# A change to a kernel

A Trainium2 kernel in Tile for eight cores. Each change is traced through the code before it is run; then its result is given, and at the end why.

## The inputs

From the reference program:

~~~python
D_MODEL = 1024
BATCH = 1
SEQ = 512
DEPTH = 2
HEAD_DIM = 64
HEADS_PER_GROUP = 4
GROUP_WIDTH = HEADS_PER_GROUP * HEAD_DIM
N_MIXERS = 4
D_MIX = N_MIXERS * GROUP_WIDTH
MLA_Q_RANK = 192
MLA_KV_RANK = 128
MLA_NOPE_DIM = HEAD_DIM
MLA_ROPE_DIM = 32
MLA_V_DIM = HEAD_DIM
ROPE_THETA = 10000.0
Q_BLOCK = 128
MOBA_BLOCK = 256
MOBA_TOPK = 3
MOBA_Q_CHUNK = 32
CONV_WIDTH = 31
NUM_BUCKETS = 32
MAX_DISTANCE = 1024
NORM_EPS = 1e-6
COLS_MLA = MLA_Q_RANK + MLA_KV_RANK + MLA_ROPE_DIM
COLS_SB = 3 * GROUP_WIDTH
COLS_MOBA = 3 * GROUP_WIDTH
COLS_CONV = 2 * GROUP_WIDTH
COLS_GATE = D_MIX
D_IN_PROJ = COLS_MLA + COLS_SB + COLS_MOBA + COLS_CONV + COLS_GATE
SPLITS = [COLS_MLA, COLS_MLA + COLS_SB, COLS_MLA + COLS_SB + COLS_MOBA,
          COLS_MLA + COLS_SB + COLS_MOBA + COLS_CONV]
kernel_name = "hymba_mla_stickbreak_moba_conformer"
_drawn_inputs = setup_float32
def setup_float32(seed: int = 0) -> dict:
    key = jax.random.key(0)
    ks = jax.random.split(key, 16)
    f32 = jnp.float32
    def nrm(k, shape, fan_in):
        return jax.random.normal(k, shape, f32) * (fan_in ** -0.5)
    def gain(k, shape):
        return 1.0 + 0.05 * jax.random.normal(k, shape, f32)
    return {
        "x": jax.random.normal(ks[0], (BATCH, SEQ, D_MODEL), f32),
        "pre_norm_g": gain(ks[1], (DEPTH, D_MODEL)),
        "w_in": nrm(ks[2], (DEPTH, D_MODEL, D_IN_PROJ), D_MODEL),
        "mla_q_norm_g": gain(ks[3], (DEPTH, MLA_Q_RANK)),
        "mla_w_uq": nrm(ks[4], (DEPTH, MLA_Q_RANK, HEADS_PER_GROUP * (MLA_NOPE_DIM + MLA_ROPE_DIM)), MLA_Q_RANK),
        "mla_kv_norm_g": gain(ks[5], (DEPTH, MLA_KV_RANK)),
        "mla_w_ukv": nrm(ks[6], (DEPTH, MLA_KV_RANK, HEADS_PER_GROUP * (MLA_NOPE_DIM + MLA_V_DIM)), MLA_KV_RANK),
        "rel_bias": 0.2 * jax.random.normal(ks[7], (NUM_BUCKETS, HEADS_PER_GROUP), f32),
        "conv_dw_w": nrm(ks[8], (DEPTH, CONV_WIDTH, GROUP_WIDTH), CONV_WIDTH),
        "conv_dw_b": 0.02 * jax.random.normal(ks[9], (DEPTH, GROUP_WIDTH), f32),
        "conv_ln_g": gain(ks[10], (DEPTH, GROUP_WIDTH)),
        "conv_ln_b": 0.02 * jax.random.normal(ks[11], (DEPTH, GROUP_WIDTH), f32),
        "conv_pw_w": nrm(ks[12], (DEPTH, GROUP_WIDTH, GROUP_WIDTH), GROUP_WIDTH),
        "conv_pw_b": 0.02 * jax.random.normal(ks[13], (DEPTH, GROUP_WIDTH), f32),
        "w_out": nrm(ks[14], (DEPTH, D_MIX, D_MODEL), D_MIX),
        "post_norm_g": gain(ks[15], (DEPTH, D_MODEL)),
    }
def setup_float32(seed=0):
    import zlib
    import numpy as np
    out = dict(_drawn_inputs(seed))
    spreads = {}
    factors = {'mla_q_norm_g': 6.989,
     'mla_kv_norm_g': 3.938,
     'conv_ln_b': 3.807,
     'conv_dw_b': 2.779,
     'conv_pw_b': 3.793}
    for name, (base, spread) in spreads.items():
        noise = np.random.default_rng([zlib.crc32(name.encode()), seed]).standard_normal(out[name].shape)
        drawn = base * np.exp(spread * noise) if base else spread * noise
        out[name] = __import__('jax').numpy.asarray(drawn.astype(out[name].dtype))
    for name, factor in factors.items():
        out[name] = (out[name] * factor).astype(out[name].dtype)
    return out
def setup_inputs():
    return {k: jnp.asarray(v).astype(jnp.bfloat16) for k, v in setup_float32(0).items()}
~~~

## The kernel

This version passes the check below. Parts that the changes do not touch are left out, as marked.

~~~python
import contextlib
import math
import numpy as np
import concourse.bass as bass
from concourse import mybir
BF = mybir.dt.bfloat16
F32 = mybir.dt.float32
F32R = mybir.dt.float32r
ACT = mybir.ActivationFunctionType
OP = mybir.AluOpType
AX = mybir.AxisListType
GROUPS = [list(range(8))]
EPS = 1e-6
WARM0 = 7
NEG = -30000.0
BUCKET_STARTS = [1, 2, 3, 4, 5, 6, 7, 8, 9, 10, 11, 12, 13, 14, 15, 16,
                 21, 27, 35, 46, 59, 77, 99, 128, 166, 216, 280, 363, 470]
def input_shard_spec():
    return {"x": (None, ("core_a", "core_b", "hbm"), None)}
def bf16_array(a):
    import ml_dtypes
    return np.asarray(a, np.float32).astype(ml_dtypes.bfloat16)
def constants():
    p = np.arange(128)
    ident = np.eye(128)
# ... lines 26 to 28 left out
    pair = ((p[:, None] % 64) == (p[None, :] % 64)).astype(np.float32) / 1024.0
# ... lines 30 to 41 left out
    cf = np.zeros((8, 128, 320), np.float32)
# ... lines 43 to 58 left out
def kernel(tc, ins, outs):
# ... lines 60 to 65 left out
    bvec = nc.dram_tensor("bias_vec", [4096], BF)
# ... lines 67 to 69 left out
    thf = tpid % 2
    w_in, w_out = ins["w_in"], ins["w_out"]
    with tc.sbuf_pool(name="sb", bufs=1) as sb, \
            tc.psum_pool(name="ps", bufs=1) as pp, contextlib.ExitStack() as stack:
        def st(name, shape, dt=BF):
            return sb.tile(shape, dt, name=name)
        def tmp(name, shape, dt=BF):
            return sb.tile(shape, dt, name=name, tag=name)
        def bank(b, dt=F32):
            return pp.tile([128, 512 if dt == F32 else 1024], dt, name=f"bank{b}", tag=f"b{b}")
        def order(inst, after, sync=True):
            cls = mybir.DependencyClass.Sync if sync else mybir.DependencyClass.NoSync
            tc.add_manual_dep(inst.ins, after.ins.name,
                              mybir.DependencyInfo(cls, mybir.DependencyReason.DATA), reason="order")
        def load(out, in_, after=None, eng=None):
            d = (eng or nc.sync).dma_start(out=out, in_=in_)
            if after is not None:
                order(d, after)
            return d
        class InOrder:
            def __init__(self, eng):
                self.eng, self.last = eng, None
# ... lines 92 to 96 left out
            def __getattr__(self, name):
                call = getattr(self.eng, name)
                return lambda *a, **k: self.follow(call(*a, **k))
        pe, pool, vec, act = (InOrder(e) for e in (nc.tensor, nc.gpsimd, nc.vector, nc.scalar))
        xb = st("xb", [128, 512])
        for half in range(2):
# ... lines 103 to 105 left out
        ident, pair_b = ip[:, 0:128], ip[:, 128:256]
# ... lines 107 to 113 left out
        cf = st("cf", [128, 320], F32)
        junkw = st("junkw", [128, 512])
        pool.memset(junkw[:], 0.0)
        pair = st("pair", [128, 128], F32)
        vec.tensor_copy(pair[:], pair_b)
        def warm(n):
            w = bank(7)
            for _ in range(n):
                pe.matmul(w[:], junkw[:, 0:128], junkw[:], start=True, stop=True)
        warm(WARM0)
        gpre = st("gpre", [128, 2, 512])
        gpost = st("gpost", [128, 2, 512])
        def load_gain(t, src, l, after=None):
            for half in range(2):
                a = src[l:l + 1, 512 * half:512 * half + 512]
                load(out=t[64 * half:64 * half + 64, l], in_=bass.AP(
                    tensor=a.tensor, offset=a.offset, ap=[[0, 64], [1, 512]]), after=after)
# ... lines 131 to 133 left out
        oh = sb.tile([33, 1024], BF, name="oh", tag="yn")
# ... lines 135 to 142 left out
        def wi(l):
            return w_in[l].rearrange("(c p) n -> p c n", p=128)
        def load_wm(l, after=None):
            wm = wms[l]
            load(out=wm[:, :, 0:352], in_=wi(l)[:, :, 0:352], after=after)
        def swap_wm(l):
            wm = wms[l]
            pool.tensor_copy(wm[:, :, 352:368], wm[:, :, 336:352])
            pool.tensor_copy(wm[:, :, 368:384], wm[:, :, 320:336])
        def load_qkv(l, i, after=None):
            for m in range(2):
                d = load(out=wqkvs[l][:, :, i, m, :],
                         in_=wi(l)[:, :, bass.ds(352 + 768 * m + 256 * i + sh * 64, 64)], after=after)
            return d
        def load_wc(l, after=None):
            for i in range(2):
                d = load(out=wcs[l][:, :, i, :], in_=wi(l)[:, :, bass.ds(1888 + 256 * i + spid * 32, 32)],
                         after=after)
            return d
        def load_wg(l, after=None):
            for m in range(3):
                load(out=wghs[l][:, :, m], in_=wi(l)[:, :, bass.ds(2400 + 256 * m + sh * 64, 64)], after=after)
        def load_wgc(l, after=None):
            load(out=wgcs[l][:], in_=wi(l)[:, :, 3168:3424], after=after)
        def load_wo(l, after=None):
            load(out=wos[l][:, 4:8, :], in_=w_out[l][512:1024].rearrange("(c p) n -> p c n", p=128),
                 after=after)
            for m in range(2):
                d = load(out=wos[l][64 * m:64 * m + 64, 0:4, :],
                         in_=w_out[l][256 * m:256 * m + 256].rearrange("(h d) n -> d h n", d=64),
                         after=after)
            return d
# ... lines 175 to 191 left out
        bv = sb.tile([4, 1024], BF, name="bv", tag="ge")
        hank = st("hank", [128, 2, 512])
        lnp = st("lnp", [128, 2, 2, 2])
        lnpf = st("lnpf", [128, 2, 2, 2], F32)
        wpw = st("wpw", [128, 2, 2, 256])
        pwb = st("pwb", [128, 2, 2])
        def bias_table():
            for i in range(2):
                ps = bank(5 + i)
                pe.matmul(ps[0:4, :], relb[:], oh[:, 512 * i:512 * i + 512], start=True, stop=True)
                (vec.tensor_copy if i else act.copy)(bv[:, 512 * i:512 * i + 512], ps[0:4, :])
        def store_bias(after):
            d = load(out=bvec[:].rearrange("(h n) -> h n", h=4), in_=bv[:])
            order(d, after, sync=False)
        def load_hank():
            for pb in range(4):
                a = bvec[bass.ds(sh * 1024 + 32 + 64 * pb - 32 * shf, 1)]
                load(out=hank[32 * pb:32 * pb + 32], in_=bass.AP(
                    tensor=a.tensor, offset=a.offset, ap=[[1, 32], [256, 2], [1, 512]]))
        def load_mla(after):
            load(out=uqa[:], in_=uq[:, 0:128, bass.ds(sh * 96, 96)].rearrange("l r n -> r l n"), after=after)
            load(out=uqb[:], in_=uq[:, 128:192, bass.ds(sh * 96, 96)].rearrange("l r n -> r l n"), after=after)
            load(out=ukv[:], in_=ins["mla_w_ukv"][:, :, bass.ds(sh * 128, 128)].rearrange("l r n -> r l n"),
                 after=after)
# ... lines 216 to 233 left out
        qpad = [[st(f"qpad{m}", [128, 256]) for m in range(2)]] * 2
        vpad = [[st(f"vpad{m}", [128, 4, 128]) for m in range(2)]] * 2
# ... lines 236 to 239 left out
        ident_r = st("ident_r", [128, 128], F32R)
# ... lines 241 to 245 left out
        wuqa = st("wuqa", [128, 2, 128], F32R)
        wuqb = st("wuqb", [64, 2, 128], F32R)
        wukv = st("wukv", [128, 2, 128], F32R)
        def cast_mla():
            for dst, src in ((wuqa, uqa), (wuqb, uqb)):
                pool.tensor_copy(dst[:, :, 0:96], src[:])
                pool.tensor_copy(dst[:, :, 96:112], src[:, :, 80:96])
                pool.tensor_copy(dst[:, :, 112:128], src[:, :, 64:80])
            pool.tensor_copy(wukv[:], ukv[:])
# ... lines 255 to 263 left out
        diag_left = [list(range(31)), list(range(31))]
        def make_diag(l, eng, n):
            for t in diag_left[l][:n]:
                if eng is act:
                    eng.mul(diag[l][:, t, :], ident, dwts[l][:, t:t + 1])
                else:
                    eng.tensor_scalar(diag[l][:, t, :], ident, dwts[l][:, t:t + 1], None, OP.mult)
            diag_left[l] = diag_left[l][n:]
        epst = st("epst", [128, 1], F32)
        pool.memset(epst[:], EPS)
        def rsqrt(out, in_):
            act.activation(out, in_, ACT.Ln, bias=epst[0:out.shape[0], :])
            act.activation(out, out, ACT.Exp, scale=-0.5)
        def rstd_pair(name, ss):
            ps = bank(3)
            pe.matmul(ps[:, 0:1], pair[:], ss, start=True, stop=True)
            r = tmp(name, [128, 1], F32)
            rsqrt(r[:], ps[:, 0:1])
            return r
        def sum_squares(name, src):
            junk = tmp("sqjunk", [128, 512])
            ss = tmp(name, [128, 1], F32)
            act.activation(junk[:], src, ACT.Square, accum_out=ss[:])
            return ss
# ... lines 288 to 297 left out
        slots = list(cc.sems)
        def broadcast(dst, src, pattern, how):
            recv = slots.pop(0)
            with tc.high_priority():
                inc = cc.remote_dma_broadcast_einops(dst, src, remote_sem=recv, **{how: pattern})
                pool.follow(cc.last_trigger)
                cc.wait_inc(recv, inc, acquire=[dst])
                e = pool.memset(evt[0:1, len(slots):len(slots) + 1], 0.0)
            return e
        stat = st("stat", [128, 4], F32)
        wrow = [4 * (k % 2) + k // 2 for k in range(8)]
        def mm(*a, **k):
            k["skip_group_check"] = True
            return pe.matmul(*a, **k)
        def sig_min(e, v):
            vec.tensor_scalar(e, v, -40.0, None, OP.max)
        def sig_act(e):
            act.activation(e, e, ACT.Exp, scale=-1.0)
            act.activation(e, e, ACT.Ln, bias=1.0)
            act.activation(e, e, ACT.Exp, scale=-1.0)
        def times(out, a, b):
            vec.tensor_tensor(out, a, b, OP.mult)
        xcur = xb[:]
        for l in range(2):
            wm, wqkv, wc, wgh, wgc, wo = wms[l], wqkvs[l], wcs[l], wghs[l], wgcs[l], wos[l]
            if l == 0:
                junk = tmp("sqjunk", [128, 512])
                act.activation(junk[:], xcur, ACT.Square, accum_out=stat[:, 3:4])
                rstd = rstd_pair("prs", stat[:, 3:4])
            h = tmp("h", [128, 512], F32R)
            tp = bank(2)
            hgs = hgs_all[l]
            hts = []
            htl = tmp("htl", [128, 8, 64])
            halves = [slice(256 * i, 256 * i + 256) for i in range(2)]
            for cols in halves:
                vec.scalar_tensor_tensor(h[:, cols], xcur[:, cols], rstd[:], gpre[:, l, cols],
                                               OP.mult, OP.mult)
            for i, cols in enumerate(halves):
                for j in (2 * i, 2 * i + 1):
                    mm(tp[:, 128 * j:128 * j + 128], h[:, 128 * j:128 * j + 128], ident_r[:],
                       start=True, stop=True)
                ht = st(f"ht{l}{i}", [128, 4, 64])
                (act.copy if i else vec.tensor_copy)(
                    ht[:].rearrange("p c r -> p (c r)"), tp[:, cols])
                e_h = broadcast(hgs[i][:], ht[:], "R p c a -> S p c R a", how="repeat")
                hts.append(ht)
            for i in range(2):
                vec.tensor_tensor(
                    htl[:, 4 * i:4 * i + 4].rearrange("p c r -> p (c r)"), tp[:, 256 * i:256 * i + 256],
                    hts[i][:].rearrange("p c r -> p (c r)"), OP.subtract)
            def own(k):
                return hts[k // 4][:, k % 4, :]
            def full(k):
                return hgs[k // 4], k % 4
            if l == 0:
                swap_wm(0)
                taps_table()
                bias_table()
                warm(4)
                store_bias(e_h)
                load_qkv(0, 0, after=e_h)
# ... lines 360 to 365 left out
            else:
                load_qkv(1, 2, after=e_h)
                load_wgc(1, after=e_h)
                load_wg(1, after=e_h)
            lat = bank(6)
            latv = lat[:, 0:192].rearrange("p (s r) -> p s r", s=3)
            for s, pieces in enumerate((((0, 0, 128),), ((0, 128, 192), (64, 320, 384)), ((0, 192, 320),))):
                for k in range(8):
                    for p0, c0, c1 in pieces:
                        p1 = p0 + c1 - c0
                        for n, src in enumerate((own(k), htl[:, k, :])):
                            mm(latv[p0:p1, s, :], wm[:, wrow[k], c0:c1], src,
                               start=k == 0 and n == 0, stop=k == 7 and n == 1, tile_position=(0, p0))
            if l == 0:
                make_diag(0, vec, 12)
                make_diag(1, act, 12)
            warm(2)
            lsq = tmp("lsq", [128, 3, 64])
            act.activation(lsq[:], latv, ACT.Square)
            lst = bank(4)
            mm(lst[:, 0:64], ones[:], lsq[:, 0, :], start=True, stop=False)
            mm(lst[:, 0:64], ones[0:64, :], lsq[0:64, 1, :], start=False, stop=True)
            mm(lst[:, 64:128], ones15[:], lsq[:, 2, :], start=True, stop=True)
            lrs = tmp("lrs", [128, 2, 64], F32)
            lts = st(f"lts{l}", [128, 3, 64], F32R)
            pool.memset(lts[96:128, 1, :].bitcast(F32), 0.0)
            k1 = tmp("k1", [96, 64], F32)
            k2 = tmp("k2", [96, 64], F32)
            vec.tensor_tensor(k1[64:96, :], latv[64:96, 1, :], cf[64:96, 0:64], OP.mult)
            vec.tensor_tensor(k2[64:96, :], latv[96:128, 1, :], cf[96:128, 0:64], OP.mult)
            vec.tensor_tensor(lts[64:96, 1, :], k1[64:96, :], k2[64:96, :], OP.add)
            act.activation(lrs[:].rearrange("p s r -> p (s r)"), lst[:, 0:128], ACT.Ln,
                                 bias=epst[:], scale=1.0 / 192)
            act.activation(lrs[:], lrs[:], ACT.Exp, scale=-0.5)
            for s, n, r in ((0, 128, 0), (1, 64, 0), (2, 128, 1)):
                vec.scalar_tensor_tensor(lts[0:n, s, :], latv[0:n, s, :], glat[0:n, l, s:s + 1],
                                               lrs[0:n, r, :], OP.mult, OP.mult)
            lg = lgs[l]
            e_l = broadcast(lg[:], lts[:], "R p s a -> S p s R a", how="repeat")
            if l == 0:
                load_wgc(0, after=e_l)
                load_wo(0, after=e_l)
                load_gain(gpost, ins["post_norm_g"], 0, e_l)
                load_gain(gpre, ins["pre_norm_g"], 1, e_l)
                load_gain(gpost, ins["post_norm_g"], 1, e_l)
                make_diag(1, act, 15)
                cast_mla()
                make_diag(0, vec, 19)
            else:
                load_wo(1, after=e_l)
            sgo = tmp("sgo", [128, 256])
            sgm = tmp("sgm", [64, 256])
            sgc = tmp("sgc", [128, 128])
            def conv_gate():
                gp = bank(5)
                for o in range(2):
                    for k in range(8):
                        mm(gp[:, 64 * o:64 * o + 64], wgc[:, wrow[k], 128 * o:128 * o + 128], own(k),
                           start=k == 0, stop=k == 7)
                e = tmp("gec", [128, 128], F32)
                sig_min(e[:], gp[:, 0:128])
                sig_act(e[:])
                times(sgc[:], gp[:, 0:128], e[:])
            if l == 1:
                conv_gate()
            kps = bank(2)
            for k in range(8):
                hg, kk = full(k)
                mm(kps[:], wqkv[:, wrow[k], 1].rearrange("p m d -> p (m d)"), hg[:, kk],
                   start=k == 0, stop=k == 7)
            kT = tmp("kT", [128, 512])
            act.copy(kT[:], kps[:])
            qps = bank(3)
            for k in range(8):
                hg, kk = full(k)
                mm(qps[:, 0:256], wqkv[:, wrow[k], 0].rearrange("p m d -> p (m d)"),
                   hg[:, kk, :, bass.ds(thf * 32, 32)], start=k == 0, stop=k == 7)
            act.mul(qpad[0][0][0:64, :], qps[0:64, 0:256], 0.125)
            vec.tensor_scalar(qpad[0][1][64:128, :], qps[64:128, 0:256], 0.125, None, OP.mult)
            def moba_mask(s, t):
                n = 512 if t else 256
                mm(s[:, 0:n], anti, hank[:, 1 - t, 0:n], start=False, stop=True)
            def mla_mask(s, t):
                mm(s[:, 256 * t:256 * t + 256], ident, ml_mask, start=False, stop=True)
            class Softmax:
                def __init__(self, tag, banks):
                    self.tag, self.banks = tag, banks
                def scores(self, q, k, mask):
                    s0, s1 = bank(self.banks[0]), bank(self.banks[1])
                    mm(s0[:, 0:256], q[:, 0:128], k[:, 0:256], start=True, stop=False)
                    mask(s0, 0)
                    mm(s1[:], q[:, 128:256], k[:, 0:512], start=True, stop=False)
                    mask(s1, 1)
                    self.s = ((s0, 0, 256), (s1, 256, 512))
                    self.nm = tmp(f"nm{self.tag}", [128, 2], F32)
                    for t, (s, lo, n) in enumerate(self.s):
                        vec.tensor_reduce(self.nm[:, t:t + 1], s[:, 0:n], AX.X, OP.max, negate=True)
                def exps(self):
                    self.rs = tmp(f"rs{self.tag}", [128, 2], F32)
                    self.P = tmp(f"P{self.tag}", [128, 768])
                    for t, (s, lo, n) in enumerate(self.s):
                        act.activation(self.P[:, lo:lo + n], s[:, 0:n], ACT.Exp,
                                             bias=self.nm[:, t:t + 1], accum_out=self.rs[:, t:t + 1])
                def norm(self):
                    vec.reciprocal(self.rs[:], self.rs[:])
                    self.D = tmp(f"D{self.tag}", [128, 2, 128])
                    for t in range(2):
                        vec.tensor_scalar(self.D[:, t, :], ident, self.rs[:, t:t + 1], None, OP.mult)
                def transposes(self):
                    P, D = self.P, self.D
                    pa, pb = bank(self.banks[1]), bank(self.banks[0])
                    for kb in range(2):
                        mm(pa[:, 256 * kb:256 * kb + 128], P[:, 128 * kb:128 * kb + 128], D[:, 0, :],
                           start=True, stop=True)
                        mm(pa[:, 256 * kb + 128:256 * kb + 256], P[:, 256 + 128 * kb:384 + 128 * kb],
                           D[:, 1, :], start=True, stop=True)
                    for kb in range(2, 4):
                        mm(pb[:, 128 * (kb - 2):128 * (kb - 1)], P[:, 256 + 128 * kb:384 + 128 * kb],
                           D[:, 1, :], start=True, stop=True)
                    self.PT = tmp(f"PT{self.tag}", [128, 768])
                    act.copy(self.PT[:, 0:512], pa[:])
                    vec.tensor_copy(self.PT[:, 512:768], pb[:, 0:256])
            def pv(o, v, PT, first, last):
                for kb in range(4):
                    if kb < 2:
                        mm(o[:, 0:256], v(kb), PT[:, 256 * kb:256 * kb + 256], start=first and kb == 0,
                           stop=False)
                    else:
                        mm(o[:, 128:256], v(kb), PT[:, 256 + 128 * kb:384 + 128 * kb], start=False,
                           stop=last and kb == 3)
# ... lines 496 to 513 left out
            def zreg(kb, t):
                if kb < 2:
                    return za[:, 256 * kb + 128 * t:256 * kb + 128 * t + 128]
                return zb[:, 128 * (kb - 2):128 * (kb - 2) + 128]
# ... lines 518 to 549 left out
            def spreg(kb, t):
                if kb < 2:
                    return sps[0][:, 256 * kb + 128 * t:256 * kb + 128 * t + 128]
                return sps[1][:, 128 * (kb - 2):128 * (kb - 2) + 128]
# ... lines 554 to 557 left out
            cvs = tmp("cvs", [128, 128])
            act.activation(cvs[:], cv[:, 0:128], ACT.Identity, bias=dwb[:, l:l + 1])
            mm(za[:, 0:256], neg_tri, sps[0][:, 0:256], start=False, stop=False)
            mm(za[:, 0:256], neg_one, sps[0][:, 256:512], start=False, stop=False)
            mm(za[:, 256:512], neg_tri, sps[0][:, 256:512], start=False, stop=False)
            for kb in range(2):
                for k2 in (2, 3):
                    mm(zreg(kb, 1), neg_one, spreg(k2, 1), start=False, stop=k2 == 3)
            mm(zb[:, 0:256], neg_tri, sps[1][:], start=False, stop=False)
            mm(zb[:, 0:128], neg_one, sps[1][:, 128:256], start=False, stop=True)
            aT = tmp("aT", [128, 768])
            act.activation(aT[:, 0:512], za[:], ACT.Exp)
            act.activation(aT[:, 512:768], zb[:, 0:256], ACT.Exp)
            ups = bank(3)
            mm(ups[:, 0:256], wuqa[:, l, :], lg[:, 0, :, bass.ds(thf * 32, 32)], start=True, stop=False)
            mm(ups[:, 0:256], wuqb[:, l, :], lg[0:64, 1, :, bass.ds(thf * 32, 32)], start=False, stop=True)
            knp = bank(2)
            mm(knp[:], wukv[:, l, :], lg[:, 2], start=True, stop=True)
            km = tmp("km", [96, 512], F32R)
            pool.tensor_copy(km[64:96, :].rearrange("p (r a) -> p r a", r=8), lg[64:96, 1])
            vmp = bank(5)
            for t in range(4):
                mm(vmp[:, 64 * t:64 * t + 64], lg[:, 2, 2 * t:2 * t + 2, :].rearrange("p r a -> p (r a)"),
                   wukv[:, l, 64:128], start=True, stop=True)
            vpv = vps[:].rearrange("p (t m d) -> p t m d", t=4, m=2)
            vmo = tmp("vmo", [128, 4, 64])
            vec.tensor_copy(vmo[:], vpv[:, :, 1, :])
            vec.tensor_copy(vpad[0][1][:, :, 64:128], vpv[:, :, 0, :])
            moba.transposes()
            qm = tmp("qm", [96, 256], F32R)
            r1 = tmp("r1", [96, 256], F32)
            r2 = tmp("r2", [96, 256], F32)
            vec.tensor_tensor(r1[64:96, :], ups[64:96, 0:256], cf[64:96, 64:320], OP.mult)
            vec.tensor_tensor(r2[64:96, :], ups[96:128, 0:256], cf[96:128, 64:320], OP.mult)
            vec.tensor_tensor(qm[64:96, :], r1[64:96, :], r2[64:96, :], OP.add)
            act.mul(qm[0:64, :], ups[0:64, 0:256], 96 ** -0.5)
            act.copy(km[0:64, :], knp[0:64, :])
            ctp = bank(4, BF)
            for i in range(2):
                pe.transpose(ctp[0:64, 128 * i:128 * i + 128], cvs[:, 64 * i:64 * i + 64], ident)
            csrc = st(f"csrc{l}", [64, 8, 32])
            vec.tensor_copy(
                csrc[:].rearrange("p (j i) c -> p i j c", i=2),
                ctp[0:64, 0:256].rearrange("p (i j c) -> p i j c", i=2, j=4))
            cg = cgs[l]
            broadcast(cg[:], csrc[:], "R p S a -> S p R a", how="rearrange")
            gp = bank(1)
            for k in range(8):
                hg, kk = full(k)
                mm(gp[:, 0:256], wgh[:, wrow[k], 0:2].rearrange("p m d -> p (m d)"),
                   hg[:, kk, :, bass.ds(thf * 32, 32)], start=k == 0, stop=k == 7)
            ge0 = tmp("ge0", [128, 256], F32)
            sig_min(ge0[:], gp[:, 0:256])
            sig_act(ge0[:])
            mla = Softmax("a", (3, 2))
            mla.scores(qm, km, mla_mask)
            vec.tensor_copy(vpad[0][0][:, :, 0:64], vmp[:, 0:256].rearrange("p (t d) -> p t d", t=4))
            times(sgo[:], gp[:, 0:256], ge0[:])
            for k in range(8):
                hg, kk = full(k)
                mm(gp[0:64, 256:512], wgh[:, wrow[k], 2], hg[:, kk, :, bass.ds(thf * 32, 32)],
                   start=k == 0, stop=k == 7)
            ge1 = tmp("ge1", [64, 256], F32)
            sig_min(ge1[:], gp[0:64, 256:512])
            mla.exps()
            sig_act(ge1[:])
            mla.norm()
            ob = bank(7)
            pv(ob[0:64], lambda kb: vmo[:, kb, :], moba.PT, True, True)
            oa = bank(0)
            pv(oa, lambda kb: vpad[0][1][:, kb, :], aT, True, False)
            times(sgm[:], gp[0:64, 256:512], ge1[:])
            obs = st(f"obs{l}", [64, 8, 32])
            times(obs[:].rearrange("p s a -> p (s a)"), ob[0:64, 0:256], sgm[:])
            obg = obgs[l]
            broadcast(obg[:], obs[:], "R p S a -> S p R a", how="rearrange")
            if l == 0:
                conv_gate()
            mla.transposes()
            cgf = cg[:].rearrange("p r c -> p (r c)")
            bst = tmp("bst", [64, 6], F32)
            vec.bn_stats(bst[:], cgf)
            bag = tmp("bag", [64, 2], F32)
            vec.bn_aggr(bag[:], bst[:])
            crs = tmp("crs", [64, 1], F32)
            rsqrt(crs[:], bag[:, 1:2])
            cn = tmp("cn", [64, 256])
            vec.tensor_scalar(cn[:], cgf, bag[:, 0:1], crs[:], OP.subtract, OP.mult)
            pv(oa, lambda kb: vpad[0][0][:, kb, :], mla.PT, False, True)
            oas = st(f"oas{l}", [128, 8, 32])
            times(oas[:].rearrange("p s a -> p (s a)"), oa[:, 0:256], sgo[:])
            oag = oags[l]
            e_o = broadcast(oag[:], oas[:], "R p S a -> S p R a", how="rearrange")
            if l == 0:
                load_wm(1, after=e_o)
                load_qkv(1, 1, after=e_o)
                load_qkv(1, 0, after=e_o)
                load_wc(1, after=e_o)
                swap_wm(1)
            stp = bank(4, BF)
            for c in range(2):
                pe.transpose(stp[:, 64 * c:64 * c + 64], cn[:, 128 * c:128 * c + 128], ident[0:64, 0:64])
            if l == 0:
                vec.tensor_copy(lnpf[:], lnp[:])
            cv2 = tmp("cv2", [128, 2, 64], F32)
            cse = tmp("cse", [128, 128], F32)
            for c in range(2):
                vec.tensor_scalar(cv2[:, c, :], stp[:, 64 * c:64 * c + 64], lnpf[:, 0, l, c:c + 1],
                                        lnpf[:, 1, l, c:c + 1], OP.mult, OP.add)
            cv2f = cv2[:].rearrange("p c r -> p (c r)")
            sig_min(cse[:], cv2f)
            sig_act(cse[:])
            sT = tmp("sT", [128, 2, 64])
            times(sT[:].rearrange("p c r -> p (c r)"), cv2f, cse[:])
            pw = bank(6)
            yc = tmp("yc", [128, 2, 64])
            for o in range(2):
                for c in range(2):
                    mm(pw[:, 64 * o:64 * o + 64], wpw[:, l, c, 128 * o:128 * o + 128], sT[:, c, :],
                       start=c == 0, stop=c == 1)
            for o in range(2):
                vec.scalar_tensor_tensor(yc[:, o, :], pw[:, 64 * o:64 * o + 64], pwb[:, l, o:o + 1],
                                               sgc[:, 64 * o:64 * o + 64], OP.add, OP.mult)
            ym = tmp("ym", [128, 2, 64])
            obv = obg[:].rearrange("p (g o f) a -> p g o (f a)", g=2, o=2)
            for o in range(2):
                vec.tensor_copy(ym[64 * o:64 * o + 64], obv[:, :, o, :])
            ya = oag[:].rearrange("p (c f) a -> p c (f a)", c=4)
            yp = bank(5)
            chunks = [(ym[:, c, :], 4 + c) for c in range(2)] + [(yc[:, c, :], 6 + c) for c in range(2)] + \
                [(ya[:, c, :], c) for c in range(4)]
            for n, (y, c) in enumerate(chunks):
                for half in range(2):
                    mm(yp[64 * half:64 * half + 64, :], y, wo[:, c, 512 * half:512 * half + 512],
                       start=n == 0, stop=n == 7, tile_position=(0, 64 * half))
            if l == 0:
                make_diag(1, act, 4)
                yg = tmp("yg", [128, 512], F32)
                vec.tensor_tensor(yg[:], yp[:], gpost[:, 0, :], OP.mult)
                junk = tmp("sqjunk", [128, 512])
                act.activation(junk[:], yp[:], ACT.Square, accum_out=stat[:, 0:1])
                junk2 = tmp("sqjunk2", [128, 512])
                act.activation(junk2[:], yg[:], ACT.Square, accum_out=stat[:, 2:3])
                junk3 = tmp("sqjunk3", [128, 512])
                vec.tensor_tensor_reduce(junk3[:], yg[:], xcur, 2.0, 0.0, OP.mult, OP.add,
                                               stat[:, 1:2])
                warm(8)
                sp_ = bank(3)
                mm(sp_[:, 0:4], pair[:], stat[:], start=True, stop=True)
                warm(8)
                spc = tmp("spc", [128, 3], F32)
                vec.tensor_copy(spc[:], sp_[:, 1:4])
                r = tmp("yr", [128, 1], F32)
                rsqrt(r[:], sp_[:, 0:1])
                tt = tmp("ytt", [128, 2], F32)
                vec.scalar_tensor_tensor(tt[:, 0:1], spc[:, 1:2], r[:], spc[:, 0:1], OP.mult, OP.add)
                vec.scalar_tensor_tensor(tt[:, 1:2], tt[:, 0:1], r[:], spc[:, 2:3], OP.mult, OP.add)
                rstd = tmp("yrstd", [128, 1], F32)
                rsqrt(rstd[:], tt[:, 1:2])
                xn = st("xn0", [128, 512], F32)
                vec.scalar_tensor_tensor(xn[:], yg[:], r[:], xcur, OP.mult, OP.add)
            else:
                yss = sum_squares("yss", yp[:])
                yrs = rstd_pair("yrs", yss[:])
                xn = st("xn1", [128, 512])
                yn = tmp("yn", [128, 512], F32)
                for i in range(2):
                    cols = slice(256 * i, 256 * i + 256)
                    vec.scalar_tensor_tensor(yn[:, cols], yp[:, cols], yrs[:], gpost[:, l, cols],
                                                   OP.mult, OP.mult)
                    vec.tensor_tensor(xn[:, cols], yn[:, cols], xcur[:, cols], OP.add)
            xcur = xn[:]
        for i in range(2):
            xall = xalls[i]
            broadcast(xall[:], xcur[:, 256 * i:256 * i + 256], "R p f -> S p R f", how="repeat")
            for half in range(2):
                lo = 512 * half + 256 * i
                nc.sync.dma_start(out=outs[0][0][:, lo:lo + 256].rearrange("(r p) d -> p r d", p=64),
                                  in_=xall[64 * half:64 * half + 64])
~~~

## The check

Each version is built for the chip and then run in the instruction-level simulator with its race detector on. The run must end, and the outputs must be finite and agree with the reference within bounds. A version can fail by a data race, a semaphore race, a deadlock, NaN or inf, wrong values, a read of memory that it has not written, or a refusal by the build. The simulator fills memory that was never written with NaN and refuses most reads of bytes that still belong to an earlier tile. Tile gives a tile its slot at its first write; tiles of one tag take their slots in the order in which the code first writes them, while other ready work may be reordered; a deadlock over slots is found when the kernel is built. The race detector takes semaphore waits and drains, with what follows from them, as order. Queue order serves between TensorE's matmuls and transposes, except in the row-tile case below; on another engine it does not order a compute instruction's write after an earlier compute instruction's read, whatever the distance. It also counts as data races, when nothing orders them, two engines on one PSUM bank and 32-partition quadrant, reads included; two matmuls from different row tiles of one tiling mode into one bank and quadrant; and two Pool instructions in which different Q7 cores both read or both write the same 16 partitions, the cores being counted from each operand's start partition. A wait on an engine's compute instruction covers its earlier compute instructions. Most reads of SBUF or PSUM bytes last written under another tensor's name are refused, padding included.

## Change 1, to the kernel above

~~~diff
--- before.py
+++ after.py
@@ -304,7 +304,8 @@
                 cc.wait_inc(recv, inc, acquire=[dst])
                 e = pool.memset(evt[0:1, len(slots):len(slots) + 1], 0.0)
             return e
-        stat = st("stat", [128, 4], F32)
+        stats = [st(f"stat{q}", [128, 4], F32) for q in range(2)]
+        vec.memset(stats[1][:], 0.0)
         wrow = [4 * (k % 2) + k // 2 for k in range(8)]
         def mm(*a, **k):
             k["skip_group_check"] = True
@@ -321,11 +322,11 @@
         for l in range(2):
             wm, wqkv, wc, wgh, wgc, wo = wms[l], wqkvs[l], wcs[l], wghs[l], wgcs[l], wos[l]
             if l == 0:
-                junk = tmp("sqjunk", [128, 512])
-                act.activation(junk[:], xcur, ACT.Square, accum_out=stat[:, 3:4])
-                rstd = rstd_pair("prs", stat[:, 3:4])
+                junk = tmp("yg", [128, 512], F32)
+                act.activation(junk[:], xcur, ACT.Square, accum_out=stats[0][:, 3:4])
+                rstd = rstd_pair("prs", stats[0][:, 3:4])
             h = tmp("h", [128, 512], F32R)
-            tp = bank(2)
+            tps = (bank(2), bank(4))
             hgs = hgs_all[l]
             hts = []
             htl = tmp("htl", [128, 8, 64])
@@ -335,16 +336,16 @@
                                                OP.mult, OP.mult)
             for i, cols in enumerate(halves):
                 for j in (2 * i, 2 * i + 1):
-                    mm(tp[:, 128 * j:128 * j + 128], h[:, 128 * j:128 * j + 128], ident_r[:],
+                    mm(tps[i][:, 128 * (j % 2):128 * (j % 2) + 128], h[:, 128 * j:128 * j + 128], ident_r[:],
                        start=True, stop=True)
                 ht = st(f"ht{l}{i}", [128, 4, 64])
                 (act.copy if i else vec.tensor_copy)(
-                    ht[:].rearrange("p c r -> p (c r)"), tp[:, cols])
+                    ht[:].rearrange("p c r -> p (c r)"), tps[i][:, 0:256])
                 e_h = broadcast(hgs[i][:], ht[:], "R p c a -> S p c R a", how="repeat")
                 hts.append(ht)
             for i in range(2):
                 vec.tensor_tensor(
-                    htl[:, 4 * i:4 * i + 4].rearrange("p c r -> p (c r)"), tp[:, 256 * i:256 * i + 256],
+                    htl[:, 4 * i:4 * i + 4].rearrange("p c r -> p (c r)"), tps[i][:, 0:256],
                     hts[i][:].rearrange("p c r -> p (c r)"), OP.subtract)
             def own(k):
                 return hts[k // 4][:, k % 4, :]
@@ -378,10 +379,16 @@
                                start=k == 0 and n == 0, stop=k == 7 and n == 1, tile_position=(0, p0))
             if l == 0:
                 make_diag(0, vec, 12)
-                make_diag(1, act, 12)
-            warm(2)
+                make_diag(1, act, 8)
             lsq = tmp("lsq", [128, 3, 64])
             act.activation(lsq[:], latv, ACT.Square)
+            kps = bank(2)
+            def k_mm(ks):
+                for k in ks:
+                    hg, kk = full(k)
+                    mm(kps[:], wqkv[:, wrow[k], 1].rearrange("p m d -> p (m d)"), hg[:, kk],
+                       start=k == 0, stop=k == 7)
+            k_mm(range(4))
             lst = bank(4)
             mm(lst[:, 0:64], ones[:], lsq[:, 0, :], start=True, stop=False)
             mm(lst[:, 0:64], ones[0:64, :], lsq[0:64, 1, :], start=False, stop=True)
@@ -404,11 +411,6 @@
             e_l = broadcast(lg[:], lts[:], "R p s a -> S p s R a", how="repeat")
             if l == 0:
                 load_wgc(0, after=e_l)
-                load_wo(0, after=e_l)
-                load_gain(gpost, ins["post_norm_g"], 0, e_l)
-                load_gain(gpre, ins["pre_norm_g"], 1, e_l)
-                load_gain(gpost, ins["post_norm_g"], 1, e_l)
-                make_diag(1, act, 15)
                 cast_mla()
                 make_diag(0, vec, 19)
             else:
@@ -416,23 +418,20 @@
             sgo = tmp("sgo", [128, 256])
             sgm = tmp("sgm", [64, 256])
             sgc = tmp("sgc", [128, 128])
-            def conv_gate():
+            def conv_gate_mm():
                 gp = bank(5)
                 for o in range(2):
                     for k in range(8):
                         mm(gp[:, 64 * o:64 * o + 64], wgc[:, wrow[k], 128 * o:128 * o + 128], own(k),
                            start=k == 0, stop=k == 7)
+                return gp
+            def conv_gate_act():
+                gp = gcp
                 e = tmp("gec", [128, 128], F32)
                 sig_min(e[:], gp[:, 0:128])
                 sig_act(e[:])
                 times(sgc[:], gp[:, 0:128], e[:])
-            if l == 1:
-                conv_gate()
-            kps = bank(2)
-            for k in range(8):
-                hg, kk = full(k)
-                mm(kps[:], wqkv[:, wrow[k], 1].rearrange("p m d -> p (m d)"), hg[:, kk],
-                   start=k == 0, stop=k == 7)
+            k_mm(range(4, 8))
             kT = tmp("kT", [128, 512])
             act.copy(kT[:], kps[:])
             qps = bank(3)
@@ -441,7 +440,7 @@
                 mm(qps[:, 0:256], wqkv[:, wrow[k], 0].rearrange("p m d -> p (m d)"),
                    hg[:, kk, :, bass.ds(thf * 32, 32)], start=k == 0, stop=k == 7)
             act.mul(qpad[0][0][0:64, :], qps[0:64, 0:256], 0.125)
-            vec.tensor_scalar(qpad[0][1][64:128, :], qps[64:128, 0:256], 0.125, None, OP.mult)
+            act.mul(qpad[0][1][64:128, :], qps[64:128, 0:256], 0.125)
             def moba_mask(s, t):
                 n = 512 if t else 256
                 mm(s[:, 0:n], anti, hank[:, 1 - t, 0:n], start=False, stop=True)
@@ -568,30 +567,6 @@
             aT = tmp("aT", [128, 768])
             act.activation(aT[:, 0:512], za[:], ACT.Exp)
             act.activation(aT[:, 512:768], zb[:, 0:256], ACT.Exp)
-            ups = bank(3)
-            mm(ups[:, 0:256], wuqa[:, l, :], lg[:, 0, :, bass.ds(thf * 32, 32)], start=True, stop=False)
-            mm(ups[:, 0:256], wuqb[:, l, :], lg[0:64, 1, :, bass.ds(thf * 32, 32)], start=False, stop=True)
-            knp = bank(2)
-            mm(knp[:], wukv[:, l, :], lg[:, 2], start=True, stop=True)
-            km = tmp("km", [96, 512], F32R)
-            pool.tensor_copy(km[64:96, :].rearrange("p (r a) -> p r a", r=8), lg[64:96, 1])
-            vmp = bank(5)
-            for t in range(4):
-                mm(vmp[:, 64 * t:64 * t + 64], lg[:, 2, 2 * t:2 * t + 2, :].rearrange("p r a -> p (r a)"),
-                   wukv[:, l, 64:128], start=True, stop=True)
-            vpv = vps[:].rearrange("p (t m d) -> p t m d", t=4, m=2)
-            vmo = tmp("vmo", [128, 4, 64])
-            vec.tensor_copy(vmo[:], vpv[:, :, 1, :])
-            vec.tensor_copy(vpad[0][1][:, :, 64:128], vpv[:, :, 0, :])
-            moba.transposes()
-            qm = tmp("qm", [96, 256], F32R)
-            r1 = tmp("r1", [96, 256], F32)
-            r2 = tmp("r2", [96, 256], F32)
-            vec.tensor_tensor(r1[64:96, :], ups[64:96, 0:256], cf[64:96, 64:320], OP.mult)
-            vec.tensor_tensor(r2[64:96, :], ups[96:128, 0:256], cf[96:128, 64:320], OP.mult)
-            vec.tensor_tensor(qm[64:96, :], r1[64:96, :], r2[64:96, :], OP.add)
-            act.mul(qm[0:64, :], ups[0:64, 0:256], 96 ** -0.5)
-            act.copy(km[0:64, :], knp[0:64, :])
             ctp = bank(4, BF)
             for i in range(2):
                 pe.transpose(ctp[0:64, 128 * i:128 * i + 128], cvs[:, 64 * i:64 * i + 64], ident)
@@ -600,7 +575,38 @@
                 csrc[:].rearrange("p (j i) c -> p i j c", i=2),
                 ctp[0:64, 0:256].rearrange("p (i j c) -> p i j c", i=2, j=4))
             cg = cgs[l]
-            broadcast(cg[:], csrc[:], "R p S a -> S p R a", how="rearrange")
+            e_c = broadcast(cg[:], csrc[:], "R p S a -> S p R a", how="rearrange")
+            if l == 0:
+                load_wo(0, after=e_c)
+                load_gain(gpost, ins["post_norm_g"], 0, e_c)
+                load_gain(gpre, ins["pre_norm_g"], 1, e_c)
+                load_gain(gpost, ins["post_norm_g"], 1, e_c)
+            ups = bank(3)
+            mm(ups[:, 0:256], wuqa[:, l, :], lg[:, 0, :, bass.ds(thf * 32, 32)], start=True, stop=False)
+            mm(ups[:, 0:256], wuqb[:, l, :], lg[0:64, 1, :, bass.ds(thf * 32, 32)], start=False, stop=True)
+            knp = bank(2)
+            mm(knp[:], wukv[:, l, :], lg[:, 2], start=True, stop=True)
+            km = tmp("km", [96, 512], F32R)
+            pool.tensor_copy(km[64:96, :].rearrange("p (r a) -> p r a", r=8), lg[64:96, 1])
+            if l == 0:
+                make_diag(1, nc.gpsimd, 8)
+            vmp = bank(5)
+            for t in range(4):
+                mm(vmp[:, 64 * t:64 * t + 64], lg[:, 2, 2 * t:2 * t + 2, :].rearrange("p r a -> p (r a)"),
+                   wukv[:, l, 64:128], start=True, stop=True)
+            qm = tmp("qm", [96, 256], F32R)
+            r1 = tmp("r1", [96, 256], F32)
+            r2 = tmp("r2", [96, 256], F32)
+            vec.tensor_tensor(r1[64:96, :], ups[64:96, 0:256], cf[64:96, 64:320], OP.mult)
+            vec.tensor_tensor(r2[64:96, :], ups[96:128, 0:256], cf[96:128, 64:320], OP.mult)
+            vec.tensor_tensor(qm[64:96, :], r1[64:96, :], r2[64:96, :], OP.add)
+            act.copy(km[0:64, :], knp[0:64, :])
+            act.mul(qm[0:64, :], ups[0:64, 0:256], 96 ** -0.5)
+            vpv = vps[:].rearrange("p (t m d) -> p t m d", t=4, m=2)
+            vmo = tmp("vmo", [128, 4, 64])
+            vec.tensor_copy(vmo[:], vpv[:, :, 1, :])
+            vec.tensor_copy(vpad[0][1][:, :, 64:128], vpv[:, :, 0, :])
+            moba.transposes()
             gp = bank(1)
             for k in range(8):
                 hg, kk = full(k)
@@ -611,38 +617,57 @@
             sig_act(ge0[:])
             mla = Softmax("a", (3, 2))
             mla.scores(qm, km, mla_mask)
-            vec.tensor_copy(vpad[0][0][:, :, 0:64], vmp[:, 0:256].rearrange("p (t d) -> p t d", t=4))
-            times(sgo[:], gp[:, 0:256], ge0[:])
+            gq = bank(6)
             for k in range(8):
                 hg, kk = full(k)
-                mm(gp[0:64, 256:512], wgh[:, wrow[k], 2], hg[:, kk, :, bass.ds(thf * 32, 32)],
+                mm(gq[0:64, 0:256], wgh[:, wrow[k], 2], hg[:, kk, :, bass.ds(thf * 32, 32)],
                    start=k == 0, stop=k == 7)
-            ge1 = tmp("ge1", [64, 256], F32)
-            sig_min(ge1[:], gp[0:64, 256:512])
             mla.exps()
-            sig_act(ge1[:])
             mla.norm()
+            vec.tensor_copy(vpad[0][0][:, :, 0:64], vmp[:, 0:256].rearrange("p (t d) -> p t d", t=4))
+            if l == 0:
+                vec.tensor_copy(lnpf[:], lnp[:])
+            times(sgo[:], gp[:, 0:256], ge0[:])
             ob = bank(7)
             pv(ob[0:64], lambda kb: vmo[:, kb, :], moba.PT, True, True)
             oa = bank(0)
             pv(oa, lambda kb: vpad[0][1][:, kb, :], aT, True, False)
-            times(sgm[:], gp[0:64, 256:512], ge1[:])
+            gcp = conv_gate_mm()
+            ge1 = tmp("ge1", [64, 256], F32)
+            sig_min(ge1[:], gq[0:64, 0:256])
+            sig_act(ge1[:])
+            def conv_norm():
+                cgf = cg[:].rearrange("p r c -> p (r c)")
+                bst = tmp("bst", [64, 6], F32)
+                vec.bn_stats(bst[:], cgf)
+                bag = tmp("bag", [64, 2], F32)
+                vec.bn_aggr(bag[:], bst[:])
+                crs = tmp("crs", [64, 1], F32)
+                rsqrt(crs[:], bag[:, 1:2])
+                cn = tmp("cn", [64, 256])
+                vec.tensor_scalar(cn[:], cgf, bag[:, 0:1], crs[:], OP.subtract, OP.mult)
+                stp = bank(4, BF)
+                for c in range(2):
+                    pe.transpose(stp[:, 64 * c:64 * c + 64], cn[:, 128 * c:128 * c + 128], ident[0:64, 0:64])
+                cv2 = tmp("cv2", [128, 2, 64], F32)
+                cse = tmp("cse", [128, 128], F32)
+                for c in range(2):
+                    vec.tensor_scalar(cv2[:, c, :], stp[:, 64 * c:64 * c + 64], lnpf[:, 0, l, c:c + 1],
+                                            lnpf[:, 1, l, c:c + 1], OP.mult, OP.add)
+                cv2f = cv2[:].rearrange("p c r -> p (c r)")
+                sig_min(cse[:], cv2f)
+                sig_act(cse[:])
+                sT = tmp("sT", [128, 2, 64])
+                times(sT[:].rearrange("p c r -> p (c r)"), cv2f, cse[:])
+                return sT
+            if l == 1:
+                sT = conv_norm()
+            mla.transposes()
+            times(sgm[:], gq[0:64, 0:256], ge1[:])
             obs = st(f"obs{l}", [64, 8, 32])
             times(obs[:].rearrange("p s a -> p (s a)"), ob[0:64, 0:256], sgm[:])
             obg = obgs[l]
             broadcast(obg[:], obs[:], "R p S a -> S p R a", how="rearrange")
-            if l == 0:
-                conv_gate()
-            mla.transposes()
-            cgf = cg[:].rearrange("p r c -> p (r c)")
-            bst = tmp("bst", [64, 6], F32)
-            vec.bn_stats(bst[:], cgf)
-            bag = tmp("bag", [64, 2], F32)
-            vec.bn_aggr(bag[:], bst[:])
-            crs = tmp("crs", [64, 1], F32)
-            rsqrt(crs[:], bag[:, 1:2])
-            cn = tmp("cn", [64, 256])
-            vec.tensor_scalar(cn[:], cgf, bag[:, 0:1], crs[:], OP.subtract, OP.mult)
             pv(oa, lambda kb: vpad[0][0][:, kb, :], mla.PT, False, True)
             oas = st(f"oas{l}", [128, 8, 32])
             times(oas[:].rearrange("p s a -> p (s a)"), oa[:, 0:256], sgo[:])
@@ -654,21 +679,9 @@
                 load_qkv(1, 0, after=e_o)
                 load_wc(1, after=e_o)
                 swap_wm(1)
-            stp = bank(4, BF)
-            for c in range(2):
-                pe.transpose(stp[:, 64 * c:64 * c + 64], cn[:, 128 * c:128 * c + 128], ident[0:64, 0:64])
-            if l == 0:
-                vec.tensor_copy(lnpf[:], lnp[:])
-            cv2 = tmp("cv2", [128, 2, 64], F32)
-            cse = tmp("cse", [128, 128], F32)
-            for c in range(2):
-                vec.tensor_scalar(cv2[:, c, :], stp[:, 64 * c:64 * c + 64], lnpf[:, 0, l, c:c + 1],
-                                        lnpf[:, 1, l, c:c + 1], OP.mult, OP.add)
-            cv2f = cv2[:].rearrange("p c r -> p (c r)")
-            sig_min(cse[:], cv2f)
-            sig_act(cse[:])
-            sT = tmp("sT", [128, 2, 64])
-            times(sT[:].rearrange("p c r -> p (c r)"), cv2f, cse[:])
+            conv_gate_act()
+            if l == 0:
+                sT = conv_norm()
             pw = bank(6)
             yc = tmp("yc", [128, 2, 64])
             for o in range(2):
@@ -683,49 +696,51 @@
             for o in range(2):
                 vec.tensor_copy(ym[64 * o:64 * o + 64], obv[:, :, o, :])
             ya = oag[:].rearrange("p (c f) a -> p c (f a)", c=4)
-            yp = bank(5)
+            yps = (bank(2), bank(1))
             chunks = [(ym[:, c, :], 4 + c) for c in range(2)] + [(yc[:, c, :], 6 + c) for c in range(2)] + \
                 [(ya[:, c, :], c) for c in range(4)]
-            for n, (y, c) in enumerate(chunks):
-                for half in range(2):
-                    mm(yp[64 * half:64 * half + 64, :], y, wo[:, c, 512 * half:512 * half + 512],
-                       start=n == 0, stop=n == 7, tile_position=(0, 64 * half))
-            if l == 0:
-                make_diag(1, act, 4)
-                yg = tmp("yg", [128, 512], F32)
-                vec.tensor_tensor(yg[:], yp[:], gpost[:, 0, :], OP.mult)
-                junk = tmp("sqjunk", [128, 512])
-                act.activation(junk[:], yp[:], ACT.Square, accum_out=stat[:, 0:1])
-                junk2 = tmp("sqjunk2", [128, 512])
-                act.activation(junk2[:], yg[:], ACT.Square, accum_out=stat[:, 2:3])
-                junk3 = tmp("sqjunk3", [128, 512])
-                vec.tensor_tensor_reduce(junk3[:], yg[:], xcur, 2.0, 0.0, OP.mult, OP.add,
-                                               stat[:, 1:2])
-                warm(8)
-                sp_ = bank(3)
-                mm(sp_[:, 0:4], pair[:], stat[:], start=True, stop=True)
-                warm(8)
+            for lo, hi in ((0, 2), (2, 4), (4, 8)):
+                for q in range(2):
+                    for n in range(lo, hi):
+                        y, c = chunks[n]
+                        for half in range(2):
+                            c0 = 512 * half + 256 * q
+                            mm(yps[q][64 * half:64 * half + 64, 0:256], y, wo[:, c, c0:c0 + 256],
+                               start=n == 0, stop=n == 7, tile_position=(0, 64 * half))
+                if hi == 4:
+                    warm(6)
+            junks = [tmp(f"sqjunk{n}", [128, 256]) for n in range(3)]
+            yg = tmp("yg", [128, 512], F32)
+            if l == 0:
+                make_diag(1, act, 31)
+            for q, cols in enumerate(halves):
+                act.activation(junks[0][:], yps[q][:, 0:256], ACT.Square, accum_out=stats[q][:, 0:1])
+                vec.tensor_tensor(yg[:, cols], yps[q][:, 0:256], gpost[:, l, cols], OP.mult)
+            if l == 0:
+                for q, cols in enumerate(halves):
+                    act.activation(junks[1][:], yg[:, cols], ACT.Square, accum_out=stats[q][:, 2:3])
+                    vec.tensor_tensor_reduce(junks[2][:], yg[:, cols], xcur[:, cols], 2.0, 0.0,
+                                                   OP.mult, OP.add, stats[q][:, 1:2])
+            n = 4 if l == 0 else 1
+            warm(4)
+            sp_ = bank(3)
+            for q in range(2):
+                mm(sp_[:, 0:n], pair[:], stats[q][:, 0:n], start=q == 0, stop=q == 1)
+            if l == 0:
+                warm(7)
+            r = tmp("yr", [128, 1], F32)
+            rsqrt(r[:], sp_[:, 0:1])
+            if l == 0:
                 spc = tmp("spc", [128, 3], F32)
                 vec.tensor_copy(spc[:], sp_[:, 1:4])
-                r = tmp("yr", [128, 1], F32)
-                rsqrt(r[:], sp_[:, 0:1])
                 tt = tmp("ytt", [128, 2], F32)
                 vec.scalar_tensor_tensor(tt[:, 0:1], spc[:, 1:2], r[:], spc[:, 0:1], OP.mult, OP.add)
                 vec.scalar_tensor_tensor(tt[:, 1:2], tt[:, 0:1], r[:], spc[:, 2:3], OP.mult, OP.add)
                 rstd = tmp("yrstd", [128, 1], F32)
                 rsqrt(rstd[:], tt[:, 1:2])
-                xn = st("xn0", [128, 512], F32)
-                vec.scalar_tensor_tensor(xn[:], yg[:], r[:], xcur, OP.mult, OP.add)
-            else:
-                yss = sum_squares("yss", yp[:])
-                yrs = rstd_pair("yrs", yss[:])
-                xn = st("xn1", [128, 512])
-                yn = tmp("yn", [128, 512], F32)
-                for i in range(2):
-                    cols = slice(256 * i, 256 * i + 256)
-                    vec.scalar_tensor_tensor(yn[:, cols], yp[:, cols], yrs[:], gpost[:, l, cols],
-                                                   OP.mult, OP.mult)
-                    vec.tensor_tensor(xn[:, cols], yn[:, cols], xcur[:, cols], OP.add)
+            xn = st(f"xn{l}", [128, 512], F32 if l == 0 else BF)
+            for cols in halves:
+                vec.scalar_tensor_tensor(xn[:, cols], yg[:, cols], r[:], xcur[:, cols], OP.mult, OP.add)
             xcur = xn[:]
         for i in range(2):
             xall = xalls[i]
~~~

### Trace

1. Hunks in order.
   - `stat` becomes `stats[0..1]`, [128, 4] F32, with `stats[1]` memset.
   - The first Square's junk takes tag `yg`; `tp` splits into `tps` on banks 2 and 4.
   - `make_diag(1, act, 8)` replaces 12. `warm(2)` goes. `kps` (bank 2) opens early, with k 0-3 before `lst` and 4-7 later.
   - `load_wo(0)` and the gain loads move from `e_l` to `e_c`; `make_diag(1, act, 15)` goes.
   - `conv_gate` splits into matmul (bank 5) and activation parts. The second `qpad` write moves to `act`.
   - `ctp` (bank 4) and its broadcast move ahead of `ups`, `knp`, `km`, `vmp`. `make_diag(1, nc.gpsimd, 8)` is new after the `km` copy.
   - The third gate moves from `gp` to `gq` (bank 6). `conv_norm` groups the norm code, called early for l=1.
   - `yp` (bank 5) becomes `yps` on banks 2 and 1, with `warm(6)` between. `make_diag(1, act, 31)` replaces 4. The tail is shared by both layers, through `sp_` (bank 3).

2. `stats`: is every element written before the matmul reads it? For l=0, n=4. In `stats[0]`, column 3 comes from the first Square, column 0 from Square of `yps`, column 2 from Square of `yg`, column 1 from the reduce. In `stats[1]`, columns 0-2 are written likewise and column 3 is the memset's 0. `start=q == 0, stop=q == 1` sums the halves in one group in bank 3, and `sp_[:, 3]` gets sum x² plus 0. For l=1, n=1 and column 0 is rewritten for both q. Complete.

3. `tps`: j=0,1 go to bank 2 columns 0 and 128; j=2,3 to bank 4 columns 0 and 128, from `j % 2`. Both readers use `tps[i][:, 0:256]`. Bank 2 is next written by `kps` and bank 4 by `lst`, both after the `htl` subtractions in the code. In layer 1 the earlier occupants are `yps[0]` (read by then) and `stp` (read into `cv2`). Slots follow code order.

4. `kps`: k=0 carries start and k=7 stop. Between them only `lst` matmuls run on TensorE, in bank 4, so no `first_mm` reaches bank 2. `full(0..3)` reads `hgs[0]`, received before.

5. Diagonals: `diag_left[1]` starts at 31; act takes 8 (23 left), gpsimd takes 8 (15 left), and `[:31]` takes the 15. `diag_left[0]` is 12 + 19 = 31. All taps for l=1 exist before layer 1. The count closes.

6. `yps` groups: order is n=0,1 for q=0, then q=1, then 2,3, then 4..7. Each (q, half) has its own bank × pair of quadrants, starts at n=0 and stops at n=7. The Trainium skill's PSUM page says `first_mm` clears the bank on the written quadrants only, so half 1 does not clear half 0. These are column tiles, both at row 0, so the row-tile hazard is absent. Bank 2 last held `mla` scores/`pa`, copied to `PT`; bank 1 held `gp`, last read by `times(sgo...)`. `warm(6)` uses bank 7 after `obs` has read `ob`.

7. Banks 5 and 6: `gcp` follows `vpad[0][0]`'s copy from `vmp`. `gq` is read by `sig_min` and `times(sgm...)` before `pw = bank(6)`. `gcp` is assigned before `conv_gate_act()` is called.

8. `ctp` in bank 4 now precedes the `vps` reads and `moba.transposes()`. If `vps` sat in bank 4, its reads would come after a later tile's first write. Its allocation is in lines left out, so this remains unsettled and is not guessed at.

9. Tag `yg`: the first junk is never read, and both halves of the real `yg` are written before its readers. `junks[2]` is only written. `oh` keeps tag `yn` alone. The SBUF change is small.

10. Broadcasts: still two for h, then l, cg, obg, oag; `slots` is popped in the same order on each core. The cg wait on Pool no longer follows the `km` copy; `csrc` needs `cvs` and `ctp`, neither of which needs `km`, so no cycle. `lnpf` is copied before `conv_norm` reads it, and `gpost` loads before `yg`.

11. The new Pool work: `make_diag(1, nc.gpsimd, 8)`. Since `eng is act` is false, it issues `tensor_scalar` on 128 partitions, SBUF to SBUF, which GpSimd can do. Here the handle is `nc.gpsimd`, not `pool = InOrder(nc.gpsimd)`, so `follow` is never called and these eight have no order edge to their neighbours. Do the neighbours use the same core-to-partition map?
    - `pool.tensor_copy(km[64:96, :]..., lg[64:96, 1])` starts at partition 64. Cores count from the start partition, so core 0 takes 64-79 and core 1 takes 80-95.
    - Each diagonal starts at partition 0; core 4 takes 64-79 and core 5 takes 80-95, reading `ident` and writing `diag[1]`.
    - So different cores read, and write, the same 16 partitions.

12. Does data order them? The diagonals read `ident` and `dwts[1]` and write `diag[1]`; `km` reads `lg`. No common tile exists, so no data dependency orders them. The Trainium skill's GPSIMD page says consecutive Pool instructions are not a barrier between Q7 cores: a core starts N+1 after finishing its own share of N. Queue order therefore does not close it.

13. Could the original have had the same pair? In layer 0 `cast_mla` ends with the 128-partition `wukv` copy, and `km` at 64 followed on Pool. Those went through `pool`, so `follow` had the chance to add an edge; its body is left out. The new instructions skip it whatever it holds.

14. Could placement save it? If all eight are issued before `e_c`'s memset, a wait by `km` on that memset would cover them, provided `follow` gives one. They are ready early, so the scheduler may hoist them into Pool's idle time. Hoisted further, next to `pool.memset(lts[96:128, 1, :]...)`, they meet the same mismatch at 96-127. In the written place, directly after `km`, no data dependency covers them. No printed line fixes the placement.

15. Moved `qpad` write: both multiplications now run on ScalarE and read disjoint partitions of `qps`, writing SBUF. Legal.

16. Weighing: the arithmetic, groups and counts hold. The fault met first would be the unordered Pool pair of `km` (cores 0-1 on 64-95) and the raw-handle diagonals (cores 4-5 there), likely on the written order but possibly avoided by hoisting. The unseen bank of `vps` is a lesser risk. The forecast is a data race between Pool instructions.

Verdict before the run: it fails with a data race (chance of passing: 42 in 100).

### Result

The version passed the check.

## Why change 1 passed

A near version deadlocked:

~~~text
concourse.bass_interp.DeadlockException: Deadlock detected!
Tile bank7_866 (needed by I-867, InstMatmult from kernel.py::99) is waiting for a slot of tag 'b7' of pool 'ps' (bufs=1); all of that tag's slots are held by bank7_849.
If the tiles on a line above must be live at the same time, raise bufs= for their tag or give some of them another tag.
Core 0, ins I-868, InstMatmult from kernel.py::99 deadlocked waiting for instruction I-867, InstMatmult from kernel.py::99 to start in instruction I-868
Core 0, ins I-869, InstMatmult from kernel.py::99 deadlocked waiting for instruction I-868, InstMatmult from kernel.py::99 to start in instruction I-869
~~~

From that version to this one:

~~~diff
--- before.py
+++ after.py
@@ -697,5 +697,5 @@
                 vec.tensor_copy(ym[64 * o:64 * o + 64], obv[:, :, o, :])
             ya = oag[:].rearrange("p (c f) a -> p c (f a)", c=4)
-            yps = (bank(5), bank(7))
+            yps = (bank(2), bank(1))
             chunks = [(ym[:, c, :], 4 + c) for c in range(2)] + [(yc[:, c, :], 6 + c) for c in range(2)] + \
                 [(ya[:, c, :], c) for c in range(4)]
~~~

The fragile place is `warm(6)`, placed while the `yps` sums are still open. Both sums start at `n == 0` and stop at `n == 7`. `warm(6)` runs when `hi == 4`, after n = 0 to 3, and `warm` takes a new `bank(7)`.

The deciding rule is Tile's slots: tag `b7` has one (`bufs=1`), and a new tile's first write needs the earlier tile released. `yps = (bank(2), bank(1))` keeps both sums off that tag, and no other tile of b1 or b2 is written until they are read. The holder of b7 is then `ob`, whose last read, `times(obs...)`, needs nothing from `warm`.

The near version had `yps = (bank(5), bank(7))`. The message gives no variable names, but its numbers fit only this: `bank7_849` is `yps[1]`, the 16 matmuls of n = 0 to 3 (4 chunks, two q, two halves) take 850 to 865, and `bank7_866` is the warm tile. The first warm matmul, I-867, waits for b7. That slot is freed only after `act.activation(junks[0][:], yps[q]...)` and the `yg` multiply, which need n = 4 to 7. Those matmuls follow `warm(6)` on `pe`, and the message shows I-868 waiting for I-867 and I-869 for I-868. The build finds the cycle, so nothing reaches a chip.

The earlier holders of banks 2 and 1 are `pa`, copied into `PT`, and `gp`, last read by `times(sgo...)`.

The trace in hindsight. Steps 11 to 14 led to the wrong forecast. They took the missing `follow` on `make_diag(1, nc.gpsimd, 8)` as a likely race with the `km` copy. The core counts are right, 0 and 1 against 4 and 5 on 64 to 95, but step 14 itself found that "No printed line fixes the placement", and step 16 still called the race likely on the written order. The run reported no such pair; what ordered or separated it is not printed, and the pass settles nothing for the chip.

Step 6 passed the real hazard: "`warm(6)` uses bank 7 after `obs` has read `ob`". It checked the holder before, not whether either open sum held b7; the `yps` line, `bank(7)` in `warm` and `if hi == 4` show that.

Step 10 speaks of "the cg wait on Pool"; `cc.wait_inc` executes nothing there by default, and accesses to `cg` wait.

Step 8's doubt is answered by the pass: with `vps` in bank 4, `ctp` would wait for its readers. If `follow`, whose body is left out, keeps `vec` in code order, they come after the `csrc` copy, a cycle that the build would refuse; if not, they can run first.

To carry over. When filler matmuls that take a single-slot PSUM tag are put inside an open accumulation, check that no tile of that accumulation uses the tag, since its readers come only after matmuls queued behind the filler.
